# A change to a kernel

A Trainium2 kernel in Tile for eight cores. Each change is traced through the code before it is run; then its result is given, and at the end why.

## The inputs

From the reference program:

~~~python
D_MODEL = 1024
BATCH = 1
SEQ = 1024
DEPTH = 1
MEM_LEN = 256
POOL_WIDTH = 512
POOL_GROUPS = 4
POOL_GROUP_DIM = POOL_WIDTH // POOL_GROUPS
POOL_WINDOWS = (2, 4, 8, 16)
MEM_HEADS = 4
MEM_HEAD_DIM = 128
MEM_WIDTH = MEM_HEADS * MEM_HEAD_DIM
RWKV_HEAD_DIM = 64
RWKV_WIDTH = D_MODEL
RWKV_HEADS = RWKV_WIDTH // RWKV_HEAD_DIM
DECAY_LORA = 64
ICLR_LORA = 64
VRES_LORA = 32
GATE_LORA = 128
RWKV_COLS = 3 * RWKV_WIDTH + DECAY_LORA + ICLR_LORA + GATE_LORA
N_BRANCH = 3
OFF_Q = POOL_WIDTH
OFF_RWKV = OFF_Q + MEM_WIDTH
OFF_GATE = OFF_RWKV + RWKV_COLS
IN_COLS = OFF_GATE + N_BRANCH * D_MODEL
D_FF = 2816
CONV_WIDTH = 3
NORM_EPS = 1e-6
LNX_EPS = 64e-5
L2_EPS = 1e-12
kernel_name = "hybrid_pool_rwkv7_memxattn_convffn"
~~~

## The kernel

This version passes the check below. Parts that the changes do not touch are left out, as marked.

~~~python
import concourse.bass as bass
import concourse.tile as tile
from concourse import mybir
from concourse.kernels.custom_comms.mesh import tile_mesh_allgather_device, tile_mesh_alltoall_device
BF = mybir.dt.bfloat16
F32 = mybir.dt.float32
I32 = mybir.dt.int32
U8 = mybir.dt.uint8
AL = mybir.AluOpType
AF = mybir.ActivationFunctionType
AX = mybir.AxisListType
S = 1024
D = 1024
OFF_Q = 512
OFF_R = 1024
OFF_G = 4352
DFF = 2816
CDEC = 0.6065306597126334
ALL = [list(range(8))]
# ... lines 20 to 36 left out
def kernel(tc: tile.TileContext, ins: dict, outs: list) -> None:
    nc = tc.nc
    mm = nc.tensor.matmul
    V = nc.vector
    A = nc.scalar
    G = nc.gpsimd
    cst = tc.alloc_tile_pool(name="cst", bufs=1)
    mnp = tc.alloc_tile_pool(name="mnp", bufs=1)
    pd = tc.alloc_tile_pool(name="pd", bufs=2, space=bass.MemoryType.PSUM)
    psm = tc.alloc_tile_pool(name="psm", bufs=2, space=bass.MemoryType.PSUM)
    pg = tc.alloc_tile_pool(name="pg", bufs=2, space=bass.MemoryType.PSUM)
    OFFS = dict(hA=0, hB=9216, wr=18432, wl=30720, wq=49472, wp=57664, mem=65856, wkv=69952)
    o_ = 34816
    for n_, sz in (("kva", 4096), ("vm", 2048), ("pr", 2048), ("prT", 2048), ("qT", 1024), ("kvo", 512), ("mn", 2048)):
        OFFS[n_] = o_
        o_ += sz
    assert o_ <= 49472
    o_ = 72000
    for n_, sz in (("mT", 4096), ("hp", 2368), ("zp", 2368), ("ic", 2080), ("s2", 2368), ("s4", 1792), ("pool_t", 1056)):
        OFFS[n_] = o_
        o_ += sz
# ... lines 58 to 64 stand in the diff
    SL = [sb0 + i * 2080 for i in range(13)]
    nb = SL[12] + 2080
    for n_, sz in (("AR", 4096), ("Bt", 2048), ("ke", 2048), ("Kt", 2048), ("GT", 2048), ("Arb", 2048), ("Aak", 2048), ("Ark", 2048),
                   ("X0", 2048), ("XT0", 2048), ("MT", 2048), ("RP", 2048), ("TPa", 2048), ("TPb", 2048),
                   ("vtok", 2048), ("btok", 2048), ("ktok", 2048), ("SS", 2176), ("wdec", 256), ("wgu", 256), ("WC", 64)):
        OFFS[n_] = nb
        nb += sz
    RE = nb
# ... lines 73 to 79 stand in the diff
    for n_, sz in (("tgs", 6272), ("tgr", 6272), ("m0", 2112)):
        OFFS[n_] = o_
# ... lines 82 to 91 stand in the diff
    assert o_ <= 65856
    OFFS["ofl"] = OFFS["mg"]
    OFFS["ob"] = OFFS["og"]
    o_ = TG
    for n_, sz in (("act", 5632), ("c0", 3072), ("c1", 3072), ("d0", 1024)):
        OFFS[n_] = o_
        o_ += sz
    OFFS["d1"] = o_
    o_ += 1024
    def T(name, shape, dt, off=None, **kw):
        return mnp.tile(list(shape), dt, name=name, offset=OFFS[name] if off is None else off, **kw)
# ... lines 103 to 108 left out
    def side(name, shape=(128, 512), dt=F32, tag=None):
        if tag is None:
            if split[0]:
                tag = "g"
            else:
                turn[0] ^= 1
                tag = "gt"[turn[0]]
        return pg.tile(list(shape), dt, name=name, tag=tag, bufs=1)
# ... lines 117 to 127 stand in the diff
    prA = cst.tile([9, 128], BF, name="prA")
    prD = cst.tile([79, 128], BF, name="prD")
    prB = cst.tile([88, 128], BF, name="prB")
    prC = cst.tile([47, 128], BF, name="prC")
    wdec = T("wdec", [128, 128], BF)
# ... lines 133 to 190 stand in the diff
    for p in range(2):
        G.iota(rowi[p * 64:p * 64 + 64, :], pattern=[[0, 64]], base=0, channel_multiplier=1)
# ... lines 193 to 198 left out
    V.scalar_tensor_tensor(cblk[:], bones[:], -1.0 / 64, ident[:], AL.mult, AL.add)
    hone = cst.tile([128, 2], BF, name="hone")
    G.memset(hone[:], 0.0)
    G.memset(hone[0:64, 0:1], 1.0)
# ... lines 203 to 210 stand in the diff
    V.tensor_tensor(xori[:], rowi[:], coli[:], AL.bitwise_xor)
    m_up = cst.tile([128, 64], U8, name="m_up")
# ... lines 213 to 217 left out
    lowf = T("lowf", [128, 64], F32, RB + 768)
# ... lines 219 to 245 left out
    halfneg = cst.tile([128, 1], F32, name="halfneg")
# ... lines 247 to 260 left out
    steps = []
    late = []
    cur = [None]
    def flush():
        while late:
            late.pop(0)()
    def fill(n=1):
# ... lines 268 to 279 left out
    def whole(n=1):
        flush()
        for _ in range(n):
            if cur[0] is None and not steps:
                return
            g_ = cur[0] or steps.pop(0)()
            cur[0] = None
            for _ in g_:
                pass
            flush()
# ... lines 290 to 293 left out
    def keepwarm(n, name):
        d_ = one(name)
        for _ in range(n):
            mm(d_[:], zer[:, 0:128], zer[:], start=True, stop=True)
    junk = cst.tile([128, 1024], BF, name="junk")
    ss = cst.tile([128, 16], F32, name="ss")
    rsx = cst.tile([128, 16], F32, name="rsx")
    prm = cst.tile([128, 88], F32, name="prm")
    prg = cst.tile([128, 8], F32, name="prg")
    warm = cst.tile([128, 4], F32, name="warm")
    def table(func):
        A.activation(warm[:, 0:1], onesb[:, 0:1], func)
# ... lines 306 to 311 stand in the diff
    hown = cst.tile([128, 8, 128], BF, name="hown")
    hA = T("hA", [128, 9, 4, 128], BF)
    hB = T("hB", [128, 9, 4, 128], BF)
    hk = lambda k: (hA if k < 4 else hB)
    G.memset(hA[:, 0, :, 110:128], 0.0)
    G.memset(hB[:, 0, :, 110:128], 0.0)
    ic = T("ic", [128, 4, 130], F32)
    tio = cst.tile([128, 130], F32, name="tio")
    G.iota(tio[:], pattern=[[1, 130]], base=-1, channel_multiplier=0, allow_small_or_imprecise_dtypes=True)
    ptab = cst.tile([128, 8], F32, name="ptab")
    G.iota(ptab[:], pattern=[[128, 8]], base=0, channel_multiplier=0, allow_small_or_imprecise_dtypes=True)
    pcol = cst.tile([128, 2], F32, name="pcol")
# ... lines 324 to 327 left out
    sg65 = T("sg65", [128, 16, 65], F32)
    G.memset(sg65[:, :, 0:1], 0.0)
    lz = T("lz", [128, 8, 256], BF)
    lzo = cst.tile([128, 256], BF, name="lzo")
# ... lines 332 to 336 left out
    with tc.collective(replica_groups=ALL, shared_outs=[hA8, hB8, lz[:]], sems=3) as cc:
        incs = []
        for kh in range(2):
            px = one(f"px8{kh}")
            for k in range(4):
                kq = 4 * kh + k
                mm(px[:, k * 128:(k + 1) * 128], xo[:, kq * 128:(kq + 1) * 128], dgx[:], start=True, stop=True)
            V.tensor_tensor(hown[:, 4 * kh:4 * kh + 4, :], px[:].rearrange("p (k c) -> p k c", k=4),
                            prg[:, 4 * kh:4 * kh + 4].unsqueeze(2).to_broadcast([128, 4, 128]), AL.mult)
            incs.append(cc.remote_dma_broadcast_einops((hA8, hB8)[kh], hown[:, 4 * kh:4 * kh + 4, :].rearrange("p k c -> p (k c)"),
                                                       remote_sem=cc.sems[kh], repeat="R p c -> S p R c"))
        plz = side("plz")
# ... lines 349 to 355 stand in the diff
        for sem_, inc_, t_ in zip(cc.sems, incs, (hA8, hB8, lz[:])):
            cc.wait_inc(sem_, inc_, acquire=[t_])
# ... lines 358 to 363 stand in the diff
    prd = cst.tile([128, 48], F32, name="prd")
    V.tensor_scalar(prd[:, 0:5], prm[:, 0:5], -1.0, 1.0, AL.mult, AL.add)
    V.tensor_scalar(prd[:, 5:7], prm[:, 5:7], 0.5, None, AL.mult)
    V.tensor_scalar(prd[:, 7:8], prm[:, 7:8], -1.0, None, AL.mult)
    V.tensor_scalar(prd[:, 8:9], prm[:, 8:9], 0.5, None, AL.mult)
# ... lines 369 to 404 stand in the diff
        pcv = side("pcv", (128, 1024), BF)
        nc.tensor.transpose(pcv[:, 0:88], prB[:], ident[0:88, 0:88])
        nc.tensor.transpose(pcv[:, 88:135], prC[:], ident[0:47, 0:47])
        nc.tensor.transpose(pcv[:, 136:215], prD[:], ident[0:79, 0:79])
        V.tensor_copy(prm[:, 9:88], pcv[:, 136:215])
        V.tensor_copy(cvw[:, 0:132], pcv[:, 0:132])
        V.tensor_scalar(prd[:, 24:27], pcv[:, 132:135], 0.5, None, AL.mult)
# ... lines 412 to 429 stand in the diff
    def s_gate(b_, half):
        def run():
            p_ = side(f"pgt{b_}{half}")
            for k in range(8):
                mm(p_[:], wr[:, k, 3 + b_, :], hk(k)[:, 1 + 4 * half:5 + 4 * half, k % 4, :], start=(k == 0), stop=(k == 7))
                yield
            def ev():
                A.activation(tgs[:, 4 * half:4 * half + 4, b_, 2:130], p_[:].rearrange("p (r c) -> p r c", r=4), AF.Tanh, scale=0.5, bias=prd[:, 24 + b_:25 + b_])
                if (b_, half) == (2, 1):
                    G.tensor_copy(tgs[:, 1:8, :, 0:2], tgs[:, 0:7, :, 128:130])
                    tgr = W["tgr"] = T("tgr", [128, 8, 3, 130], BF)
                    tile_mesh_alltoall_device(tc, tgr[:].rearrange("p r b c -> p r (b c)"), tgs[:].rearrange("p r b c -> p r (b c)"), replica_groups=ALL)
# ... lines 442 to 454 left out
    def s_q():
# ... lines 456 to 462 left out
    def s_vm():
# ... lines 464 to 470 left out
    def s_sc(g2):
        def run():
# ... lines 473 to 477 left out
            def ev():
                V.tensor_reduce(mx[:, 2 * g2:2 * g2 + 2], pss[:].rearrange("p (a b) -> p a b", a=2), AX.X, AL.max)
                V.tensor_scalar(mx[:, 2 * g2:2 * g2 + 2], mx[:, 2 * g2:2 * g2 + 2], -sc, None, AL.mult)
                for i in range(2):
                    hh = 2 * g2 + i
                    A.activation(pr[:, hh, :], pss[:, i * 256:(i + 1) * 256], AF.Exp, scale=sc, bias=mx[:, hh:hh + 1],
                                 accum_out=sme[:, hh:hh + 1])
                if g2 == 1:
                    V.reciprocal(sme[:], sme[:])
                    for hh in range(4):
                        V.tensor_scalar(pr[:, hh, :], pr[:, hh, :], sme[:, hh:hh + 1], None, AL.mult)
            late.append(ev)
        return run
    def s_pt():
# ... lines 492 to 497 left out
    def s_po():
# ... lines 499 to 504 left out
        def ev():
            A.activation(oT[:, :, 2:130], po[:].rearrange("p (a b) -> p a b", a=4), AF.Copy)
            G.tensor_copy(hx[:, 0:8].rearrange("p (a b) -> p a b", b=2), oT[:, :, 128:130])
            G.tensor_copy(hx[:, 8:24].rearrange("p (a b) -> p a b", b=2), xT[:, :, 128:130])
            tile_mesh_allgather_device(tc, hxr[:, 1:9, :], hx[:], "R p c -> S p R c", replica_groups=ALL)
# ... lines 510 to 518 left out
    def s_zp(g2):
        def run():
# ... lines 521 to 527 left out
            def ev():
# ... lines 529 to 541 left out
    def s_mix(g2):
        def run():
            pmx = side(f"pmx{g2}")
            for i in range(2):
                mm(pmx[:, i * 130:(i + 1) * 130], plw[:, 2 * g2 + i, :], pool_t[:, 2 * g2 + i, :], start=True, stop=True)
            yield
            def ev():
                for i in range(2):
                    g = 2 * g2 + i
                    A.activation(mix[:, g, :], pmx[:, i * 130:(i + 1) * 130], AF.Identity, scale=prm[:, 16 + g:17 + g], bias=prd[:, 12 + g:13 + g])
            late.append(ev)
        return run
    mtp = cst.tile([128, 2, 3, 130], BF, name="mtp")
    CB = [(0, 3), (3, 3), (6, 2)]
    def s_m0(c0, cn, br):
        def run():
            wt, rh = ((W["wpp"], mix), (W["wpm"], oT))[br]
# ... lines 559 to 562 left out
            for i in range(cn):
                for g in range(4):
                    mm(p_[:, i * 130:(i + 1) * 130], wt[:, g, (c0 + i) * 128:(c0 + i + 1) * 128], rh[:, g, :], start=(g == 0), stop=(g == 3))
                yield
            def ev():
                V.scalar_tensor_tensor(mtp[:, br, 0:cn, :], W["tgr"][:, c0:c0 + cn, 2 * br, :], 1.0, p_[:, 0:cn * 130].rearrange("p (a b) -> p a b", a=cn), AL.add, AL.mult)
                if br == 1:
                    G.tensor_tensor(m0[:, c0:c0 + cn, :], mtp[:, 0, 0:cn, :], mtp[:, 1, 0:cn, :], AL.add)
            late.append(ev)
        return run
    gfpost = cst.tile([128, 1024], BF, name="gfpost")
# ... lines 574 to 583 stand in the diff
        wdma(out=t[:], in_=ins["w_ffn_down"][0, 256 * j:256 * (j + 1)].rearrange("(k p) c -> p k c", p=128))
        wdw[2 * j] = t[:, 0, :]
        wdw[2 * j + 1] = t[:, 1, :]
    zps = {}
    HS = [slice(0, 512), slice(512, 1024)]
    def zmm(t, half, kh):
        if t not in zps:
            zps[t] = big(f"z{t}")
# ... lines 592 to 599 stand in the diff
    def lmix(t, z, t1):
        src = lz[:, :, t * 128:t * 128 + 128]
        z3 = z[:].rearrange("p (r c) -> p r c", r=8)
        t3 = t1[:].rearrange("p (r c) -> p r c", r=8)
        V.scalar_tensor_tensor(z3[:, :, 1:128], src[:, :, 0:127], prm[:, t:t + 1], t3[:, :, 1:128], AL.mult, AL.add)
        V.scalar_tensor_tensor(z3[:, 1:8, 0:1], src[:, 0:7, 127:128], prm[:, t:t + 1], t3[:, 1:8, 0:1], AL.mult, AL.add)
        V.tensor_copy(z[:, 0:1], t1[:, 0:1])
    def s_load(lst, last=False):
        for wn, src, n in lst:
            wt = W[wn] = T(wn, [128, n, 1024], BF)
            for i in range(n // 2):
                wdma(out=wt[:, 2 * i:2 * i + 2, :], in_=ins[src][0, 256 * i:256 * i + 256].rearrange("(k p) c -> p k c", p=128))
        if last:
# ... lines 613 to 631 stand in the diff
        y = cst.tile([128, n], F32, name=name + "y")
        t = cst.tile([128, n], F32, name=name + "t")
        yb = T(name + "b", [128, n, 64], BF)
        ops = [lambda: V.tensor_scalar(x[:], src, eps, None, AL.add),
               lambda: V.tensor_scalar(y[:].bitcast(I32), x[:].bitcast(I32), -0.5, float(0x5F3759DF), AL.mult, AL.add)]
        for _ in range(2):
# ... lines 638 to 647 left out
    def head_bcast(ps, yb, t0, n):
        for i in range(n):
            mm(ps[:, i * 128:(i + 1) * 128], yb[:, (t0 + i) * 2:(t0 + i) * 2 + 2, :].rearrange("p a b -> p (a b)"), ident[:],
               start=True, stop=True)
        return ps
    zk, zrr, zv = (T(f"zr{t}", [128, 1024], BF) for t in (2, 3, 4))
    zl = T("zr0", [128, 1024], BF)
    t1l = T("t1_0", [128, 1024], F32)
# ... lines 656 to 662 stand in the diff
    lmix_t1(0, t1l)
# ... lines 664 to 670 stand in the diff
    zmm(3, 1, 0)
    zmm(3, 0, 1)
    mix_rows(2, zk, t1k)
    tw = T("tw", [128, 1024], F32)
    ta = T("ta", [128, 1024], F32)
    cum = T("cum", [128, 16, 65], F32)
# ... lines 677 to 679 left out
    for i, sl in enumerate(HS):
# ... lines 681 to 683 left out
    def twx(i):
        sl = HS[i]
# ... lines 686 to 704 left out
    for i, sl in enumerate(HS):
        pa = side(f"pa{i}")
# ... lines 707 to 731 stand in the diff
    A.activation(Wi[:], cum[:, :, 1:65], AF.Exp, scale=CDEC)
    WC = T("WC", [128, 16], F32)
# ... lines 734 to 745 stand in the diff
    Aak = T("Aak", [128, 2, 8, 64], BF)
    Ark = T("Ark", [128, 2, 8, 64], BF)
# ... lines 748 to 774 left out
    cpX(0)
    cpG(0)
# ... lines 777 to 784 stand in the diff
    vtok = T("vtok", [128, 8, 2, 64], BF)
    AZ = T("AZ", [128, 2, 8, 2, 64], BF)
# ... lines 787 to 789 left out
    bon = T("bon", [128, 1024], BF)
    gg = T("gg", [128, 1024], BF)
    sgd = T("sgd", [128, 1024], BF)
    def tok_mm(src_of, name):
        ps = side(name, (128, 1024), BF)
        for tt in range(8):
# ... lines 796 to 805 stand in the diff
    def u_K(h, i):
        ps = side(f"gK{h}{i}")
# ... lines 808 to 812 left out
        else:
            def ev():
                A.activation(Ark[:, h], q8(ps[:]), AF.Copy)
                G.tensor_tensor(Ark[:, h], Ark[:, h], bc8(mb_upe), AL.mult)
            late.append(ev)
    def u_v(half):
        pv = side(f"pv{half}")
        for t_ in range(4):
            tt = 4 * half + t_
            mm(pv[:, t_ * 128:(t_ + 1) * 128], zv[:, tt * 128:(tt + 1) * 128], cblk[:], start=True, stop=True)
        late.append(lambda: A.activation(vtok[:, 4 * half:4 * half + 4].rearrange("p q h v -> p (q h v)"), pv[:], AF.Copy))
    def u_b():
        ps = tok_mm(lambda tt: Bt[:, 2 * tt:2 * tt + 2, :].rearrange("p c t -> p (c t)"), "ptb")
        V.tensor_copy(btok[:], ps)
    def u_k():
        ps = tok_mm(lambda tt: Kt[:, 2 * tt:2 * tt + 2, :].rearrange("p c t -> p (c t)"), "ptk")
        V.tensor_copy(ktok[:], ps)
    def u_z(h):
        pz = side(f"pz{h}")
        for q, p in units:
            mm(pz[rows(p), q * 64:(q + 1) * 64], Aak[rows(p), h, q, :], vtok[rows(p), q, h, :], start=True, stop=True)
        late.append(lambda: A.activation(AZ[:, h, :, 1, :], q8(pz[:]), AF.Copy))
# ... lines 835 to 838 left out
    def b_gate():
        A.activation(sgd[:], zg[:], AF.Tanh, scale=0.5)
        G.tensor_scalar(sgd[:], sgd[:], 0.5, 0.5, AL.mult, AL.add)
    def b_lmix():
# ... lines 843 to 845 left out
    pbs = {}
    def b_gmm(half):
        sl = HS[half]
        pgu = side(f"pgu{half}")
        mm(pgu[:], wgu[:], sgd[:, sl], start=True, stop=True)
# ... lines 851 to 857 stand in the diff
        V.tensor_tensor(bon[:, sl], pbs[half][:, 256 * i:256 * i + 256], zv[:, sl], AL.mult)
    def b_bon2(qt):
        sl = slice(256 * qt, 256 * qt + 256)
        V.scalar_tensor_tensor(bon[:, sl], bon[:, sl], prm[:, 11:12], gg[:, sl], AL.add, AL.mult)
    def b_bonh(half):
        b_bmm(half)
        b_bon(half, 0)
        b_bon(half, 1)
# ... lines 866 to 875 stand in the diff
            pt = one(f"pt{k}{h}")
            for q, p in units:
# ... lines 878 to 881 left out
        flush()
        for u in midA[k]:
# ... lines 884 to 898 left out
        flush()
        for u in midB[k]:
            u()
    PQ = T("PQ", [128, 2, 8, 2, 64], BF)
    for h in range(2):
        pq = pd.tile([128, 8, 2, 64], F32, name=f"pq{h}", tag="d")
        for q, p in units:
# ... lines 906 to 913 stand in the diff
    pM = pd.tile([128, 2, 8, 64], F32, name="pM", tag="d")
    for p in range(2):
        mm(pM[:, p], ident[:], bc8(m_eq), start=True, stop=False)
    for h in range(2):
        for q, p in units:
            mm(pM[rows(h), p, q, :], PQ[rows(p), h, q, 0, :], btok[rows(p), q, h, :], start=False, stop=(q == 7))
    pN = pd.tile([128, 2, 8, 64], F32, name="pN", tag="d")
    for h in range(2):
        for q, p in units:
            mm(pN[rows(h), p, q, :], btok[rows(p), q, h, :], PQ[rows(p), h, q, 1, :], start=True, stop=False)
            mm(pN[rows(h), p, q, :], ktok[rows(p), q, h, :], vtok[rows(p), q, h, :], start=False, stop=True)
    for qh in range(2):
        qs = slice(4 * qh, 4 * qh + 4)
        A.activation(MT[:, :, qs, :], pM[:, :, qs, :], AF.Copy)
# ... lines 928 to 941 stand in the diff
        for q, p in units:
            mm(pY[rows(h), p, q, :], PQ[rows(p), h, q, 1, :], Arb[rows(p), h, q, :], start=True, stop=False)
            mm(pY[rows(h), p, q, :], vtok[rows(p), q, h, :], Ark[rows(p), h, q, :], start=False, stop=True)
        if h:
            for p in range(2):
                A.activation(Yb[:, :, p, :], pY[:, p], AF.Copy)
    yo = T("yo", [128, 8, 130], BF)
# ... lines 949 to 956 left out
    def tail_a(hf):
        sl = HS[hf]
        V.tensor_tensor(y[:, sl], pYa[hf], Yb[:, 4 * hf:4 * hf + 4].rearrange("p q a t -> p (q a t)"), AL.add)
        A.activation(ysq[:, sl], y[:, sl], AF.Square)
    def tail_b(hf):
        pvv[hf] = side(f"pvv{hf}", tag="t")
        for tt in range(4):
            mm(pvv[hf][:, tt * 2:tt * 2 + 2], ysq[:, 512 * hf + tt * 128:512 * hf + (tt + 1) * 128], hmean[:], start=True, stop=True)
    def tail_g(hf):
        sl = HS[hf]
        V.tensor_tensor(yg[:, sl], y[:, sl], ggw[:, sl], AL.mult)
    def tail_c(hf):
        pby = side(f"pby{hf}", tag="t")
        head_bcast(pby, nyb[hf], 0, 4)
        sl = HS[hf]
        V.tensor_tensor(y1[:, sl], yg[:, sl], pby[:], AL.mult)
    def tail_d(hf):
        sl = HS[hf]
        V.tensor_tensor(yo[:, 4 * hf:4 * hf + 4, 2:130], y1[:, sl].rearrange("p (r c) -> p r c", r=4),
                        bon[:, sl].rearrange("p (r c) -> p r c", r=4), AL.add)
    def t_newton():
        nyb[0], o_ = newton_ops(pvv[0][:, 0:8], 8, 64e-5, "ny0")
        nops.extend(o_)
    def n2():
# ... lines 981 to 988 stand in the diff
            pS = one(f"pS{c}")
            for h in range(2):
                mm(pS[rows(h), 0:64], MT[rows(h), p, q, :], SS[rows(h), c, :], start=True, stop=True)
            V.scalar_tensor_tensor(SS[:, c + 1, :], pS[:, 0:64], WC[:, c:c + 1], NW[:, p, q, :], AL.mult, AL.add)
        if c == 3:
            intra_y(1)
# ... lines 995 to 997 left out
        if c >= 3:
            for cc in ((1, 2, 3) if c == 3 else (c,)):
                qq, pp = divmod(cc, 2)
                for h in range(2):
                    o_ = pYa[cc // 8][rows(h), (cc % 8) * 64:(cc % 8 + 1) * 64]
                    mm(o_, SS[rows(h), cc, :], RP[rows(h), pp, qq, :], start=True, stop=False)
                    mm(o_, SS[rows(h), cc, :], AR[rows(h), 1, cc, :], start=False, stop=True)
        for u in acts.get(c, []):
# ... lines 1006 to 1026 stand in the diff
    steps += m0steps
    drain()
# ... lines 1029 to 1036 stand in the diff
        load_dn(j)
    m0, wpr, wo = W["m0"], W["wpr"], W["wo"]
    pO = [pd.tile([128, 1024], F32, name="pO", tag="d"), side("pO2", tag="t")]
# ... lines 1040 to 1073 left out
    for i in range(2):
        sl = slice(4 * i, 4 * i + 4)
# ... lines 1076 to 1085 left out
    for j in range(11):
        cv = []
        for gv in range(2):
# ... lines 1089 to 1102 left out
        for half in range(2):
            sl = slice(half * 512, half * 512 + 512)
# ... lines 1105 to 1108 left out
    for k in range(8):
        nc.tensor.transpose(px1[:, k * 128:(k + 1) * 128], x1[:, k, 2:130], ident[:])
    xrow = T("xrow", [128, 1024], BF, OFFS["x1g"])
    A.activation(xrow[:], px1[:], AF.Copy)
    A.activation(junk[:], pF[:], AF.Square, accum_out=ss[:, 11:12])
    rs3 = rstd1(ss[:, 11:12], "rs3", 1024, 1e-6)
    ofl = T("ofl", [128, 1024], F32)
# ... lines 1116 to 1122 stand in the diff
        p_.release()
~~~

## The check

Each version is built for the chip and then run in the instruction-level simulator with its race detector on. The run must end, and the outputs must be finite and agree with the reference within bounds. A version can fail by a data race, a semaphore race, a deadlock, NaN or inf, wrong values, a read of memory that it has not written, or a refusal by the build. The simulator fills memory that was never written with NaN and refuses most reads of bytes that still belong to an earlier tile. Tile gives a tile its slot at its first write; tiles of one tag take their slots in the order in which the code first writes them, while other ready work may be reordered; a deadlock over slots is found when the kernel is built.

## Change 1, to the kernel above

~~~diff
--- before.py
+++ after.py
@@ -58,7 +58,7 @@
     assert o_ <= 88384, o_
     OFFS["s8"] = OFFS["mT"]
     OFFS["s16"] = OFFS["mT"] + 1216
-    OFFS.update(wpr=0, wo=16384, wpp=49472, wpm=57664)
+    OFFS.update(wpr=49472, wo=65856, wpp=33088, wpm=41280)
     RB = 88384
     FS = [RB + i * 4160 for i in range(4)]
     sb0 = RB + 4 * 4160
@@ -73,7 +73,7 @@
     OFFS.update({"zr0": SL[0], "zr1": SL[1], "zr2": SL[2], "zr3": SL[3], "zr4": SL[4], "lor": SL[5], "sgd": SL[6],
                  "msk65": SL[7], "W65": SL[8], "Wi": SL[9], "fk": SL[10], "na": SL[11], "kk": SL[12], "sq": SL[10], "nkb": SL[8],
                  "ny0b": SL[9], "ny1b": SL[9] + 1024, "ggw": SL[5], "b1": SL[1], "rkr": SL[10], "gg": SL[11], "y": SL[12], "ysq": SL[3], "yg": FS[0], "y1": FS[0] + 2080,
-                 "bon": SL[2], "tw": FS[1], "ta": FS[0], "sg65": FS[2], "cum": FS[3], "NW": FS[2], "Yb": FS[3], "AZ": FS[0], "PQ": FS[1],
+                 "bon": SL[2], "zraw": FS[1], "tw": FS[1], "ta": FS[0], "sg65": FS[2], "cum": FS[3], "NW": FS[2], "Yb": FS[3], "AZ": FS[0], "PQ": FS[1],
                  "t1_0": FS[0], "t1_1": SL[7], "t1_2": OFFS["vtok"], "t1_3": OFFS["Arb"], "t1_4": FS[2]})
     o_ = (RE + 63) // 64 * 64
     TG = o_
@@ -82,10 +82,10 @@
         o_ += sz
     OFFS["lz"] = OFFS["tgr"] + 2304
     OFFS["yo"] = SL[0]
-    UPO = [65856, 74048, 33088, 41280] + [RB + 8192 * i for i in range(7)]
-    WDO = [RB + 7 * 8192 + 2048 * i for i in range(12)] + [2048 * i for i in range(10)]
+    UPO = [0, 8192, 16384, 24576] + [RB + 8192 * i for i in range(7)]
+    WDO = [RB + 7 * 8192 + 2048 * i for i in range(12)] + [49472 + 2048 * i for i in range(10)]
     assert WDO[11] + 2048 <= RE, (WDO[11], RE)
-    o_ = 49472
+    o_ = 33088
     for n_, sz in (("mg", 2112), ("sqo", 2112), ("og", 2112), ("x1", 2112), ("x1g", 2112), ("h2", 2112)):
         OFFS[n_] = o_
         o_ += sz
@@ -117,11 +117,12 @@
     w_in = ins["w_in"][0]
     mu = ins["mu_shift"]
     prG = cst.tile([8, 128], BF, name="prG")
-    nc.sync.dma_start(out=prG[:], in_=ins["norm_mix_pre"][0].rearrange("(r c) -> r c", c=128))
     wr = T("wr", [128, 8, 6, 128], BF)
     wl = T("wl", [128, 8, 2, 128], BF)
     xo = cst.tile([128, 1024], BF, name="xo")
     nc.sync.dma_start(out=xo[:], in_=ins["x"][0])
+    nc.sync.dma_start(out=wl[:].rearrange("p k t c -> p k (t c)"), in_=w_in[:, OFF_R + 3072:OFF_R + 3328].rearrange("(k p) c -> p k c", p=128))
+    nc.sync.dma_start(out=prG[:], in_=ins["norm_mix_pre"][0].rearrange("(r c) -> r c", c=128))
     pid_s = nc.sync.partition_id()
     def ldw(t, off):
         nc.sync.dma_start(out=wr[:, :, t, :], in_=w_in[:, bass.ds(pid_s * 128 + off, 128)].rearrange("(k p) c -> p k c", p=128))
@@ -133,58 +134,44 @@
     wgu = T("wgu", [128, 128], BF)
     rc = lambda ap: ap.rearrange("(r c) -> r c", c=128)
     dma = nc.sync.dma_start
-    dma(out=wl[:].rearrange("p k t c -> p k (t c)"), in_=w_in[:, OFF_R + 3072:OFF_R + 3328].rearrange("(k p) c -> p k c", p=128))
+    ldw(0, OFF_R + 1024)
+    dma(out=prA[2:5, :], in_=mu[0, 0:3072].rearrange("(j c) -> j c", c=1024)[:, bass.ds(pid_s * 128, 128)])
     for i, n in enumerate(["w0", "a0", "k_k", "k_a"]):
-        nc.scalar.dma_start(out=prA[5 + i:6 + i, :], in_=ins[n][:, :])
-    nc.scalar.dma_start(out=prA[0:2, :], in_=rc(mu[0, 3072:3328]))
-    ldw(0, OFF_R + 1024)
-    for j, t in ((1, 2), (0, 3), (2, 4)):
-        dma(out=prA[t:t + 1, :], in_=mu[0:1, bass.ds(pid_s * 128 + j * 1024, 128)])
-    mem = T("mem", [128, 2, 1024], BF)
-    dma(out=mem[:], in_=ins["mem"][0].rearrange("(t p) c -> p t c", p=128))
+        dma(out=prA[5 + i:6 + i, :], in_=ins[n][:, :])
+    dma(out=prA[0:2, :], in_=rc(mu[0, 3072:3328]))
     dma(out=wdec[0:64, :], in_=ins["w_up_decay"][0])
     dma(out=wdec[64:128, :], in_=ins["w_up_a"][0])
-    dma(out=prD[11:19, :], in_=rc(ins["mem_norm"]))
-    dma(out=prC[44:47, :], in_=ins["gate_b"][0])
-    ldw(1, OFF_R)
     dma(out=prD[0:1, :], in_=ins["r_k"].rearrange("a h n -> a (h n)"))
     dma(out=prD[1:2, :], in_=ins["ln_x_w"][:, :])
     dma(out=prD[2:3, :], in_=ins["ln_x_b"][:, :])
     dma(out=prD[3:7, :], in_=rc(ins["pool_b"][0]))
     dma(out=prD[7:11, :], in_=rc(ins["pool_scale"][0]))
+    dma(out=prD[11:19, :], in_=rc(ins["mem_norm"]))
     dma(out=prD[19:27, :], in_=rc(ins["norm_mix_post"][0]))
     dma(out=prD[27:35, :], in_=rc(ins["norm_ffn_pre"][0]))
     dma(out=prD[35:79, :], in_=rc(ins["conv_b"][0]))
     dma(out=prB[:], in_=ins["conv_w"][0, 0:2, :].rearrange("j (r c) -> (j r) c", c=128))
     dma(out=prC[0:44, :], in_=rc(ins["conv_w"][0, 2, :]))
+    dma(out=prC[44:47, :], in_=ins["gate_b"][0])
     dma(out=wgu[:], in_=ins["w_up_g"][0])
-    ldw(2, OFF_R + 2048)
     chain = []
-    def wdma(out, in_):
+    SYNC = mybir.DependencyInfo(mybir.DependencyClass.Sync, mybir.DependencyReason.DATA)
+    def wdma(out, in_, after=None):
         i_ = nc.sync.dma_start(out=out, in_=in_)
+        if after is not None:
+            tc.add_manual_dep(i_.ins, after.ins.name, SYNC, reason="keep this load behind an exchange")
         if len(chain) >= 3:
-            tc.add_manual_dep(i_.ins, chain[-3].ins.name, mybir.DependencyInfo(mybir.DependencyClass.Sync, mybir.DependencyReason.DATA),
+            tc.add_manual_dep(i_.ins, chain[-3].ins.name, SYNC,
                               reason="bound the loads in flight ahead of an exchange")
         chain.append(i_)
-    wkv = T("wkv", [128, 8, 128], BF)
-    wdma(out=wkv[:], in_=ins["w_mem_kv"][0].rearrange("(k p) c -> p k c", p=128))
-    wq = T("wq", [128, 8, 512], BF)
-    wp = T("wp", [128, 8, 512], BF)
-    def ldg(b_):
-        wdma(out=wr[:, :, 3 + b_, :], in_=w_in[:, bass.ds(pid_s * 128 + (OFF_G + 1024 * b_), 128)].rearrange("(k p) c -> p k c", p=128))
-    for b_ in range(3):
-        ldg(b_)
-    for t_, o_ in ((wq, OFF_Q), (wp, 0)):
-        for i in range(2):
-            wdma(out=t_[:, 4 * i:4 * i + 4], in_=w_in[512 * i:512 * i + 512, o_:o_ + 512].rearrange("(k p) c -> p k c", p=128))
-    plw = cst.tile([128, 4, 128], BF, name="plw")
-    wdma(out=plw[:], in_=ins["pool_w"][0].rearrange("g c d -> c g d"))
     ET = mybir.EngineType
     msched = tc.manual_schedule(engines={ET.PE, ET.DVE, ET.Activation, ET.Pool})
     msched.__enter__()
     ident = cst.tile([128, 128], BF, name="ident")
     onesb = cst.tile([128, 128], BF, name="onesb")
     G.memset(onesb[:], 1.0)
+    zer = cst.tile([128, 512], BF, name="zer")
+    G.memset(zer[:], 0.0)
     G.affine_select(out=ident[:], in_=onesb[:], pattern=[[-1, 128]], compare_op=AL.is_equal, fill=0.0, base=0, channel_multiplier=1)
     rowi = T("rowi", [128, 64], I32, RB + 0)
     coli = T("coli", [128, 64], I32, RB + 256)
@@ -203,8 +190,6 @@
     G.memset(hone[64:128, 1:2], 1.0)
     hmean = cst.tile([128, 2], BF, name="hmean")
     V.tensor_scalar(hmean[:], hone[:], 1.0 / 64, None, AL.mult)
-    zer = cst.tile([128, 512], BF, name="zer")
-    G.memset(zer[:], 0.0)
     epst = cst.tile([128, 1], F32, name="epst")
     G.memset(epst[:], 1e-6)
     xori = T("xori", [128, 64], I32, RB + 512)
@@ -306,6 +291,7 @@
     table(AF.Abs_reciprocal_sqrt)
     A.activation(junk[:], xo[:], AF.Square, accum_out=ss[:, 8:9])
     A.activation(rsx[:, 8:9], ss[:, 8:9], AF.Abs_reciprocal_sqrt, scale=1.0 / 1024, bias=epst[:])
+    keepwarm(7, "wu0")
     pG = side("pG", (128, 1024), BF)
     nc.tensor.transpose(pG[:, 0:8], prG[:], ident[0:8, 0:8])
     V.tensor_copy(prg[:], pG[:, 0:8])
@@ -349,7 +335,7 @@
         for t in range(2):
             for k in range(8):
                 mm(plz[:, t * 128:(t + 1) * 128], wl[:, k, t, :], hown[:, k, :], start=(k == 0), stop=(k == 7))
-        A.activation(lzo[:], plz[:, 0:256], AF.Copy)
+        lzc = A.activation(lzo[:], plz[:, 0:256], AF.Copy)
         G.memset(msk65[:], 1.0)
         G.memset(msk65[:, :, 0:1], 0.0)
         incs.append(cc.remote_dma_broadcast_einops(lz[:], lzo[:], remote_sem=cc.sems[2], repeat="R p c -> S p R c"))
@@ -358,6 +344,24 @@
     TP += [idfill(f"TP{k}", OFFS["TPa" if k % 2 else "TPb"]) for k in range(1, 3)]
     for g in range(4):
         G.memset(ic[:, g, 17:130], 1.0 / (2 << g))
+    for t_, o_ in ((1, OFF_R), (2, OFF_R + 2048)):
+        wdma(out=wr[:, :, t_, :], in_=w_in[:, bass.ds(pid_s * 128 + o_, 128)].rearrange("(k p) c -> p k c", p=128), after=lzc)
+    def ldg(b_):
+        wdma(out=wr[:, :, 3 + b_, :], in_=w_in[:, bass.ds(pid_s * 128 + (OFF_G + 1024 * b_), 128)].rearrange("(k p) c -> p k c", p=128))
+    wq = T("wq", [128, 8, 512], BF)
+    wp = T("wp", [128, 8, 512], BF)
+    ldg(0)
+    mem = T("mem", [128, 2, 1024], BF)
+    wdma(out=mem[:], in_=ins["mem"][0].rearrange("(t p) c -> p t c", p=128))
+    ldg(1)
+    for t_, o_ in ((wq, OFF_Q), (wp, 0)):
+        for i in range(2):
+            wdma(out=t_[:, 4 * i:4 * i + 4], in_=w_in[512 * i:512 * i + 512, o_:o_ + 512].rearrange("(k p) c -> p k c", p=128))
+    wkv = T("wkv", [128, 8, 128], BF)
+    wdma(out=wkv[:], in_=ins["w_mem_kv"][0].rearrange("(k p) c -> p k c", p=128))
+    plw = cst.tile([128, 4, 128], BF, name="plw")
+    wdma(out=plw[:], in_=ins["pool_w"][0].rearrange("g c d -> c g d"))
+    ldg(2)
     pA = side("pA", (128, 1024), BF)
     nc.tensor.transpose(pA[:, 0:9], prA[:], ident[0:9, 0:9])
     V.tensor_copy(prm[:, 0:9], pA[:, 0:9])
@@ -369,36 +373,13 @@
     V.tensor_scalar(prd[:, 9:10], prm[:, 8:9], -0.5, 1.0, AL.mult, AL.add)
     mT = T("mT", [128, 8, 256], BF)
     dmt = [T(f"dm{t}", [128, 128], BF, OFFS["mn"] + 256 * t) for t in range(2)]
-    for t in range(2):
-        A.activation(junk[:], mem[:, t, :], AF.Square, accum_out=ss[:, 9 + t:10 + t])
-    A.activation(rsx[:, 9:11], ss[:, 9:11], AF.Abs_reciprocal_sqrt, scale=1.0 / 1024, bias=epst[:])
     hp = T("hp", [128, 8, 146], BF)
     V.tensor_copy(hp[:, :, 18:146], hown[:])
-    for t in range(2):
-        V.tensor_scalar(dmt[t][:], ident[:], rsx[:, 9 + t:10 + t], None, AL.mult)
     xT = cst.tile([128, 8, 130], BF, name="xT")
     pxo = side("pxo", (128, 1024), BF)
     for k in range(8):
         nc.tensor.transpose(pxo[:, k * 128:(k + 1) * 128], xo[:, k * 128:(k + 1) * 128], ident[:])
     V.tensor_copy(xT[:, :, 2:130], pxo[:].rearrange("p (k c) -> p k c", k=8))
-    for t in range(2):
-        for kh in range(2):
-            pm = side(f"pm{t}{kh}")
-            for k in range(4):
-                kq = 4 * kh + k
-                mm(pm[:, k * 128:(k + 1) * 128], mem[:, t, kq * 128:(kq + 1) * 128], dmt[t][:], start=True, stop=True)
-            mo_ = mT[:, 4 * kh:4 * kh + 4, t * 128:(t + 1) * 128]
-            if kh:
-                V.tensor_copy(mo_, pm[:].rearrange("p (k c) -> p k c", k=4))
-            else:
-                A.activation(mo_, pm[:].rearrange("p (k c) -> p k c", k=4), AF.Copy)
-    pid_v = nc.vector.partition_id()
-    V.tensor_copy(pcol[:, 0:1], ptab[:, bass.ds(pid_v, 1)])
-    V.tensor_scalar(pcol[:, 1:2], pcol[:, 0:1], 1.0, None, AL.min)
-    for g in range(4):
-        V.tensor_scalar(ic[:, g, 0:17], tio[:, 0:17], pcol[:, 0:1], float(2 << g), AL.add, AL.min)
-    V.tensor_scalar(ic[:, :, 0:17], ic[:, :, 0:17], 1.0, None, AL.max)
-    V.reciprocal(ic[:, :, 0:17], ic[:, :, 0:17])
     cvw = cst.tile([128, 136], F32, name="cvw")
     bonr = cst.tile([128, 128], BF, name="bonr")
     def late_params():
@@ -412,18 +393,48 @@
         V.tensor_tensor(prd[:, 12:16], prm[:, 12:16], prm[:, 16:20], AL.mult)
         V.tensor_scalar(prd[:, 16:24], prm[:, 28:36], 0.5, None, AL.mult)
         V.tensor_scalar(bonr[:], bones[:], prm[:, 9:10], None, AL.mult)
+    pid_v = nc.vector.partition_id()
+    V.tensor_copy(pcol[:, 0:1], ptab[:, bass.ds(pid_v, 1)])
+    V.tensor_scalar(pcol[:, 1:2], pcol[:, 0:1], 1.0, None, AL.min)
+    for g in range(4):
+        V.tensor_scalar(ic[:, g, 0:17], tio[:, 0:17], pcol[:, 0:1], float(2 << g), AL.add, AL.min)
+    V.tensor_scalar(ic[:, :, 0:17], ic[:, :, 0:17], 1.0, None, AL.max)
+    V.reciprocal(ic[:, :, 0:17], ic[:, :, 0:17])
+    late_params()
     kvo = T("kvo", [128, 256], BF)
     kva = T("kva", [128, 8, 256], BF)
-    def s_kv():
+    def s_kv0():
+        for t in range(2):
+            A.activation(junk[:], mem[:, t, :], AF.Square, accum_out=ss[:, 9 + t:10 + t])
+        rm = cst.tile([128, 2], F32, name="rm")
+        G.tensor_scalar(rm[:], ss[:, 9:11], 1.0 / 1024, 1e-6, AL.mult, AL.add)
+        G.tensor_tensor(rm[:], rm[:], halfneg[:].to_broadcast([128, 2]), AL.pow)
+        for t in range(2):
+            V.tensor_scalar(dmt[t][:], ident[:], rm[:, t:t + 1], None, AL.mult)
+        return
+        yield
+    def s_kv1():
+        for t in range(2):
+            for kh in range(2):
+                pm = side(f"pm{t}{kh}")
+                for k in range(4):
+                    kq = 4 * kh + k
+                    mm(pm[:, k * 128:(k + 1) * 128], mem[:, t, kq * 128:(kq + 1) * 128], dmt[t][:], start=True, stop=True)
+                mo_ = mT[:, 4 * kh:4 * kh + 4, t * 128:(t + 1) * 128]
+                if kh:
+                    V.tensor_copy(mo_, pm[:].rearrange("p (k c) -> p k c", k=4))
+                else:
+                    A.activation(mo_, pm[:].rearrange("p (k c) -> p k c", k=4), AF.Copy)
+        return
+        yield
+    def s_kv2():
         pkv = side("pkv")
         for k in range(8):
             mm(pkv[:, 0:256], wkv[:, k, :], mT[:, k, :], start=(k == 0), stop=(k == 7))
-            if k % 2:
-                yield
-        def ev():
-            A.activation(kvo[:], pkv[:, 0:256], AF.Copy)
-            tile_mesh_allgather_device(tc, kva[:], kvo[:], "R p c -> S p R c", replica_groups=ALL)
-        late.append(ev)
+        A.activation(kvo[:], pkv[:, 0:256], AF.Copy)
+        tile_mesh_allgather_device(tc, kva[:], kvo[:], "R p c -> S p R c", replica_groups=ALL)
+        return
+        yield
     tgs = T("tgs", [128, 8, 3, 130], BF)
     W = {}
     G.memset(tgs[:, 0, :, 0:2], 0.0)
@@ -574,10 +585,10 @@
     upw = [None] * 11
     wdw = [None] * 22
     wup = ins["w_ffn_up"][0]
-    def load_up(j):
+    def load_up(j, after=None):
         t = T(f"up{j}", [128, 8, 2, 256], BF, UPO[j])
         for gv in range(2):
-            wdma(out=t[:, :, gv, :], in_=wup[:, gv * DFF + j * 256:gv * DFF + (j + 1) * 256].rearrange("(k p) c -> p k c", p=128))
+            wdma(out=t[:, :, gv, :], in_=wup[:, gv * DFF + j * 256:gv * DFF + (j + 1) * 256].rearrange("(k p) c -> p k c", p=128), after=after)
         upw[j] = t
     def load_dn(j):
         t = T(f"dn{j}", [128, 2, 1024], BF, WDO[2 * j])
@@ -592,8 +603,9 @@
         for k in range(4 * kh, 4 * kh + 4):
             mm(zps[t][:, half * 512:(half + 1) * 512], wr[:, k, t - 2, :], hk(k)[:, 1 + 4 * half:5 + 4 * half, k % 4, :],
                start=(k == 0), stop=(k == 7))
+    PM = {2: 3, 3: 2}
     def mix_rows(t, z, t1):
-        V.scalar_tensor_tensor(z[:, 1:1024], zps[t][:, 0:1023], prm[:, t:t + 1], t1[:, 1:1024], AL.mult, AL.add)
+        V.scalar_tensor_tensor(z[:, 1:1024], zps[t][:, 0:1023], prm[:, PM[t]:PM[t] + 1], t1[:, 1:1024], AL.mult, AL.add)
         V.tensor_copy(z[:, 0:1], t1[:, 0:1])
     def lmix_t1(t, t1):
         A.activation(t1[:].rearrange("p (r c) -> p r c", r=8), lz[:, :, t * 128:t * 128 + 128], AF.Copy, scale=prd[:, t:t + 1])
@@ -613,19 +625,7 @@
             wdma(out=gfpost[:], in_=ins["norm_ffn_post"][0:1, :].to_broadcast([128, 1024]))
         return
         yield
-    def s_loadA():
-        return s_load((("wpp", "w_proj_pool", 4), ("wpm", "w_proj_mem", 4)))
-    def s_loadB():
-        return s_load((("wpr", "w_proj_rwkv", 8), ("wo", "w_o", 8)), True)
-    def s_load1(js):
-        def run():
-            for j in js:
-                load_up(j)
-            return
-            yield
-        return run
-    steps += [s_gate(0, 0), s_kv, s_gate(0, 1), s_gate(1, 0), s_gate(1, 1), s_gate(2, 0), s_gate(2, 1), s_loadB,
-              s_q, s_zp(0), s_vm, s_sc(0), s_sc(1), s_zp(1), s_loadA, s_pt, s_po, s_mix(0), s_mix(1), s_load1((0, 1, 2, 3))]
+    steps += [s_gate(0, 0), s_gate(0, 1)]
     m0steps = [s_m0(c0, cn, br) for c0, cn in CB for br in range(2)]
     def newton_ops(src, n, eps, name):
         x = cst.tile([128, n], F32, name=name + "x")
@@ -656,7 +656,7 @@
     t1k = T("t1_2", [128, 1024], F32)
     t1r = T("t1_3", [128, 1024], F32)
     table(AF.Tanh)
-    keepwarm(6, "wu0")
+    keepwarm(3, "wu1")
     zmm(2, 0, 0)
     zmm(2, 1, 0)
     zmm(3, 0, 0)
@@ -664,7 +664,7 @@
     lmix(0, zl, t1l)
     zmm(2, 0, 1)
     zmm(2, 1, 1)
-    A.activation(t1k[:], zps[2][:], AF.Copy, scale=prd[:, 2:3])
+    A.activation(t1k[:], zps[2][:], AF.Copy, scale=prd[:, 3:4])
     lor = T("lor", [128, 1024], BF)
     A.activation(lor[0:64, :], zl[0:64, :], AF.Tanh)
     G.tensor_copy(lor[64:128, :], zl[64:128, :])
@@ -707,25 +707,11 @@
         mm(pa[:], wdec[64:128, :], lor[64:128, sl], start=True, stop=True)
         A.activation(ta[:, sl], pa[:], AF.Tanh, scale=0.5, bias=prd[:, 6:7])
     G.tensor_scalar(na[:], ta[:], -0.5, -0.5, AL.mult, AL.add)
-    A.activation(t1r[:], zps[3][:], AF.Copy, scale=prd[:, 3:4])
-    late_params()
-    V.tensor_copy(hp[:, 0:4, 0:18], hA[:, bass.ds(pid_v, 1), :, 110:128].rearrange("p o k c -> p (o k) c"))
-    V.tensor_copy(hp[:, 4:8, 0:18], hB[:, bass.ds(pid_v, 1), :, 110:128].rearrange("p o k c -> p (o k) c"))
+    A.activation(t1r[:], zps[3][:], AF.Copy, scale=prd[:, 2:3])
     mix_rows(3, zrr, t1r)
-    whole(1)
+    for _ in steps.pop(0)():
+        pass
     pbk = [head_bcast(one(f"pbk{i}"), nkb, 4 * i, 4) for i in range(2)]
-    z4 = []
-    t1v = T("t1_4", [128, 1024], F32)
-    for half in range(2):
-        z_ = side(f"z4{half}")
-        for k in range(8):
-            mm(z_[:], wr[:, k, 2, :], hk(k)[:, 1 + 4 * half:5 + 4 * half, k % 4, :], start=(k == 0), stop=(k == 7))
-        z4.append(z_)
-    kk = T("kk", [128, 1024], BF)
-    fk = T("fk", [128, 1024], BF)
-    V.tensor_scalar(fk[:], ta[:], prd[:, 8:9], prd[:, 9:10], AL.mult, AL.add)
-    for i, sl in enumerate(HS):
-        V.scalar_tensor_tensor(kk[:, sl], zk[:, sl], prd[:, 7:8], pbk[i][:], AL.mult, AL.mult)
     W65 = T("W65", [128, 16, 65], BF)
     A.activation(W65[:], cum[:], AF.Exp, scale=-CDEC)
     Wi = T("Wi", [128, 16, 64], BF)
@@ -734,12 +720,26 @@
     A.activation(WC[:], cum[:, :, 64], AF.Exp, scale=-CDEC)
     AR = T("AR", [128, 2, 16, 64], BF)
     G.tensor_tensor(AR[:, 1], c16(zrr[:]), W65[:, :, 1:65], AL.mult)
+    kk = T("kk", [128, 1024], BF)
+    for i, sl in enumerate(HS):
+        V.scalar_tensor_tensor(kk[:, sl], zk[:, sl], prd[:, 7:8], pbk[i][:], AL.mult, AL.mult)
     b1 = T("b1", [128, 1024], BF)
     V.tensor_tensor(b1[:], kk[:], na[:], AL.mult)
     V.tensor_tensor(AR[:, 0], c16(kk[:]), W65[:, :, 0:64], AL.mult)
     Bt = T("Bt", [128, 16, 64], BF)
     V.tensor_tensor(Bt[:], c16(b1[:]), Wi[:], AL.mult)
-    G.tensor_tensor(wkv[:], wkv[:], prm[:, 20:28].unsqueeze(2).to_broadcast([128, 8, 128]), AL.mult)
+    fk = T("fk", [128, 1024], BF)
+    V.tensor_scalar(fk[:], ta[:], prd[:, 8:9], prd[:, 9:10], AL.mult, AL.add)
+    zraw = T("zraw", [128, 1024], F32)
+    t1v = T("t1_4", [128, 1024], F32)
+    for half in range(2):
+        z_ = side(f"z4{half}")
+        for k in range(8):
+            mm(z_[:], wr[:, k, 2, :], hk(k)[:, 1 + 4 * half:5 + 4 * half, k % 4, :], start=(k == 0), stop=(k == 7))
+        flush()
+        A.activation(zraw[:, HS[half]], z_[:], AF.Copy)
+        A.activation(t1v[:, HS[half]], z_[:], AF.Copy, scale=prd[:, 4:5])
+    whole(1)
     ke = T("ke", [128, 1024], BF)
     Kt = T("Kt", [128, 16, 64], BF)
     Arb = T("Arb", [128, 2, 8, 64], BF)
@@ -777,8 +777,6 @@
     cpXT(0)
     cpX(1)
     cpG(1)
-    for half in range(2):
-        A.activation(t1v[:, HS[half]], z4[half][:], AF.Copy, scale=prd[:, 4:5])
     for h in range(2):
         A.activation(Arb[:, h], gBs[h][:, :, 1, :], AF.Copy)
         G.tensor_tensor(Arb[:, h], Arb[:, h], bc8(mb_upe), AL.mult)
@@ -796,10 +794,8 @@
             nc.tensor.transpose(ps[:, tt * 128:(tt + 1) * 128], src_of(tt), ident[:])
         return ps[:].rearrange("p (q h t) -> p q h t", q=8, h=2)
     def u_zv():
-        V.scalar_tensor_tensor(zv[:, 1:512], z4[0][:, 0:511], prm[:, 4:5], t1v[:, 1:512], AL.mult, AL.add)
+        V.scalar_tensor_tensor(zv[:, 1:1024], zraw[:, 0:1023], prm[:, 4:5], t1v[:, 1:1024], AL.mult, AL.add)
         V.tensor_copy(zv[:, 0:1], t1v[:, 0:1])
-        V.scalar_tensor_tensor(zv[:, 512:513], z4[0][:, 511:512], prm[:, 4:5], t1v[:, 512:513], AL.mult, AL.add)
-        V.scalar_tensor_tensor(zv[:, 513:1024], z4[1][:, 0:511], prm[:, 4:5], t1v[:, 513:1024], AL.mult, AL.add)
     def u_A():
         ps = tok_mm(lambda tt: AR[:, 0, 2 * tt:2 * tt + 2, :].rearrange("p c t -> p (c t)"), "psA")
         late.append(lambda: [A.activation(AZ[:, h, :, 0, :], ps[:, :, h, :], AF.Copy) for h in range(2)])
@@ -851,7 +847,7 @@
         A.activation(gg[:, sl], pgu[:], AF.Copy)
         A.activation(ggw[:, sl], pgu[:], AF.Copy, scale=prm[:, 10:11])
     def b_bmm(half):
-        pbs[half] = side(f"pb{half}")
+        pbs[half] = side(f"pb{half}", tag="t")
         mm(pbs[half][:], bonr[:], rkr[:, HS[half]], start=True, stop=True)
     def b_bon(half, i):
         sl = slice(512 * half + 256 * i, 512 * half + 256 * i + 256)
@@ -866,10 +862,27 @@
     def u_ke():
         V.tensor_tensor(ke[:], zk[:], fk[:], AL.mult)
         V.tensor_tensor(Kt[:], c16(ke[:]), Wi[:], AL.mult)
-    midA = {1: [u_zv], 2: [u_A], 3: [lambda: u_v(0)], 4: [u_b], 5: [u_k]}
-    midB = {1: [u_ke, lambda: whole(1)], 2: [lambda: u_K(0, 0), lambda: u_K(1, 0), lambda: whole(1)], 3: [b_lmix, lambda: u_v(1), b_gate, lambda: whole(1)],
-            4: [lambda: u_z(0), lambda: u_z(1), flush, lambda: b_gmm(0), lambda: b_gmm(1), lambda: whole(1)],
-            5: [lambda: u_K(0, 1), lambda: u_K(1, 1), flush, lambda: b_bonh(0), lambda: whole(1)]}
+    def run(*fs):
+        flush()
+        for f in fs:
+            for _ in f():
+                pass
+            flush()
+    def u_hp():
+        G.tensor_tensor(wkv[:], wkv[:], prm[:, 20:28].unsqueeze(2).to_broadcast([128, 8, 128]), AL.mult)
+        V.tensor_copy(hp[:, 0:4, 0:18], hA[:, bass.ds(pid_v, 1), :, 110:128].rearrange("p o k c -> p (o k) c"))
+        V.tensor_copy(hp[:, 4:8, 0:18], hB[:, bass.ds(pid_v, 1), :, 110:128].rearrange("p o k c -> p (o k) c"))
+    def load(*lst):
+        for wn, src, n in lst:
+            wt = W[wn] = T(wn, [128, n, 1024], BF)
+            for i in range(n // 2):
+                wdma(out=wt[:, 2 * i:2 * i + 2, :], in_=ins[src][0, 256 * i:256 * i + 256].rearrange("(k p) c -> p k c", p=128))
+    midA = {1: [], 2: [u_A], 3: [lambda: u_v(0)], 4: [u_b], 5: [u_k]}
+    midB = {1: [u_ke, u_zv, u_hp, lambda: run(s_kv0, s_q)],
+            2: [lambda: u_K(0, 0), lambda: u_K(1, 0), lambda: run(s_kv1, s_kv2)],
+            3: [lambda: u_v(1), b_lmix, b_gate, lambda: run(s_zp(0), s_zp(1)), lambda: load(("wpr", "w_proj_rwkv", 8))],
+            4: [lambda: u_z(0), lambda: u_z(1), flush, lambda: run(s_vm, s_sc(0), s_sc(1))],
+            5: [lambda: u_K(0, 1), lambda: u_K(1, 1), lambda: run(s_mix(0), s_mix(1)), lambda: load(("wo", "w_o", 8)), lambda: b_gmm(0), lambda: b_gmm(1)]}
     for k in range(1, 6):
         mk = hu(mlev[k][:], k, 0).unsqueeze(1).to_broadcast([128, 8, 32 >> k, 1 << k])
         for h in range(2):
@@ -906,8 +919,7 @@
             mm(pq[rows(p), q, :, :], XT[rows(p), h, q, :], AZ[rows(p), h, q, :, :], start=True, stop=True)
         V.tensor_copy(PQ[:, h, :, 0, :], pq[:, :, 0, :])
         A.activation(PQ[:, h, :, 1, :], pq[:, :, 1, :], AF.Copy)
-    b_bonh(1)
-    whole(1)
+    run(s_pt)
     MT = T("MT", [128, 2, 8, 64], BF)
     NW = T("NW", [128, 2, 8, 64], F32)
     WCv = WC[:].rearrange("p (q a) -> p a q", a=2)
@@ -928,14 +940,18 @@
         V.tensor_tensor(NW[:, :, qs, :], pN[:, :, qs, :], WCv[:, :, qs].unsqueeze(3).to_broadcast([128, 2, 4, 64]), AL.mult)
     SS = T("SS", [128, 17, 64], BF)
     V.tensor_copy(SS[:, 1, :], NW[:, 0, 0, :])
+    run(s_gate(1, 0))
     pR = pd.tile([128, 2, 8, 64], F32, name="pR", tag="d")
     for h in range(2):
         for q, p in units:
             mm(pR[rows(h), p, q, :], PQ[rows(p), h, q, 0, :], Arb[rows(p), h, q, :], start=True, stop=True)
     RP = T("RP", [128, 2, 8, 64], BF)
     A.activation(RP[:], pR[:], AF.Copy)
-    flush()
+    run(s_po)
+    load(("wpp", "w_proj_pool", 4), ("wpm", "w_proj_mem", 4))
+    wdma(out=gfpost[:], in_=ins["norm_ffn_post"][0:1, :].to_broadcast([128, 1024]))
     split[0] = True
+    steps += [s_gate(1, 1), s_gate(2, 0), s_gate(2, 1)]
     pY = pd.tile([128, 2, 8, 64], F32, name="pY", tag="d")
     Yb = T("Yb", [128, 8, 2, 64], F32)
     def intra_y(h):
@@ -981,8 +997,13 @@
         for _ in range(2):
             if nops:
                 nops.pop(0)()
-    acts = {1: [lambda: intra_y(0)], 4: [lambda: b_bon2(0)], 5: [lambda: b_bon2(1)], 6: [lambda: b_bon2(2)], 7: [lambda: b_bon2(3)], 8: [lambda: tail_a(0)],
-            9: [lambda: tail_b(0), lambda: tail_g(0)], 10: [t_newton, n2], 11: [n2], 12: [n2], 13: [n2, n2], 14: [lambda: tail_c(0), lambda: tail_d(0)]}
+    def early_up():
+        for j in range(2):
+            load_up(j)
+    acts = {1: [lambda: intra_y(0)], 2: [lambda: b_bmm(0), lambda: b_bon(0, 0)], 3: [lambda: b_bon(0, 1)], 4: [lambda: b_bmm(1), lambda: b_bon(1, 0)],
+            5: [lambda: b_bon(1, 1)], 6: [lambda: b_bon2(0)], 7: [lambda: b_bon2(1)], 8: [lambda: tail_a(0)],
+            9: [lambda: tail_b(0), lambda: tail_g(0)], 10: [t_newton, n2, n2], 11: [n2, lambda: b_bon2(2)], 12: [n2, lambda: b_bon2(3)], 13: [n2],
+            14: [lambda: tail_c(0), lambda: tail_d(0), early_up, lambda: table(AF.Abs_reciprocal_sqrt)]}
     for c in range(1, 16):
         q, p = divmod(c, 2)
         if c < 15:
@@ -1006,21 +1027,18 @@
             u()
         fill(2)
     tail_a(1)
-    table(AF.Abs_reciprocal_sqrt)
     tail_g(1)
     tail_b(1)
     eln = cst.tile([128, 1], F32, name="eln")
     G.memset(eln[:], 64e-5)
     nyb[1] = T("ny1b", [128, 8, 64], BF)
     A.activation(nyb[1][:], pvv[1][:, 0:8].unsqueeze(2).to_broadcast([128, 8, 64]), AF.Abs_reciprocal_sqrt, bias=eln[:])
-    fill(3)
     tail_c(1)
     tail_d(1)
     G.memset(yo[:, 0, 0:2], 0.0)
-    G.tensor_copy(yo[:, 1:8, 0:2], yo[:, 0:7, 128:130])
+    yoc = G.tensor_copy(yo[:, 1:8, 0:2], yo[:, 0:7, 128:130])
     yrecv = cst.tile([128, 8, 130], BF, name="yrecv")
     tile_mesh_alltoall_device(tc, yrecv[:], yo[:], replica_groups=ALL)
-    whole(1)
     split[0] = False
     drain()
     s_halo()
@@ -1029,8 +1047,8 @@
     table(AF.Abs_reciprocal_sqrt)
     msched.__exit__(None, None, None)
     for j in range(11):
-        if j >= 4:
-            load_up(j)
+        if j >= 2:
+            load_up(j, yoc if j == 2 else None)
         if j >= 5:
             load_dn(j - 5)
     for j in range(6, 11):
@@ -1116,7 +1134,7 @@
     ob = T("ob", [128, 1024], BF)
     V.scalar_tensor_tensor(ofl[:], pF[:], rs3[:], gfpost[:], AL.mult, AL.mult)
     V.tensor_tensor(ob[:], ofl[:], xrow[:], AL.add)
-    oall = T("oall", [128, 8, 1024], BF, 33088)
+    oall = T("oall", [128, 8, 1024], BF, 0)
     tile_mesh_allgather_device(tc, oall[:], ob[:], "R p c -> S p R c", replica_groups=ALL)
     nc.sync.dma_start(out=outs[0][0].rearrange("(r p) c -> p r c", p=128), in_=oall[:])
     for p_ in (pg, psm, pd, mnp, cst):
~~~

### Trace

1. The hunks, in diff order.
 - Offsets: `wpr=49472, wo=65856, wpp=33088, wpm=41280`. `zraw` is added at FS[1], UPO[0..3] becomes 0..24576, the late WDO entries move to 49472 up, and the `mg` group starts at 33088.
 - Parameter loads are reordered. `prA[2:5]` becomes one DMA. `mem`, `wkv`, `wq`, `wp`, `plw` and the gate loads move behind `lzc`.
 - `zer` moves up and a `keepwarm(7,...)` is added.
 - `s_kv` splits into `s_kv0/1/2`, with the mem norm on G. `late_params` moves earlier.
 - `PM` swaps the mu columns; `prd` columns 2 and 3 swap.
 - `z4` is evacuated into `zraw`/`t1v`. The midA/midB lists use `run` and `load`. `b_bmm` uses tag "t".
 - `acts` is rearranged, with `early_up` at c=14. `load_up(2, yoc)` is added and `oall` moves to 0.

2. Is a mu column mismatched? The old code put j=1 in row 2 and j=0 in row 3. `mu[0, 0:3072].rearrange("(j c) -> j c", c=1024)` puts j=0,1,2 in rows 2,3,4. Slot 0 of `wr`, which `zmm` reads for t=2, is loaded from `OFF_R + 1024`, the block that went with j=1. `PM[2]=3` and `scale=prd[:, 3:4]` both pick j=1 for it. For t=3, `PM[3]=2` and `prd[:, 2:3]` pick j=0. v keeps column 4. prA rows 0:2, 2:5 and 5..8 cover all nine that the transpose reads. prD is covered from 0 to 78, prC from 0 to 46. Consistent.

3. Is something read before its first write? `zer` is memset ahead of the first `keepwarm`. `late_params()` is called after `cvw` and `bonr` exist and after all the prD/prB/prC DMAs. `halfneg` is a named fp32 tile made earlier. `rm` is written by `G.tensor_scalar` from `ss[:, 9:11]`, whose two columns the Square accumulators have just filled. The G operands are all SBUF, as the Trainium skill's GPSIMD page requires. `wkv` is scaled by `prm[:, 20:28]` in `u_hp` at k=1; 9+11=20 is mem_norm. `s_kv2` reads it at k=2. The order holds.

4. Do the new weight offsets cover a live tile?
 - `wpr` is 49472..65856, on `wq` and `wp`. `s_q` runs at k=1 and both `s_zp` in k=3, before `load(("wpr",...))` in the same list.
 - `wo` is 65856..82240, on mem, wkv, mT (also s8, s16), hp, zp and most of ic (80832..82912). Its load follows `run(s_mix(0), s_mix(1))` at k=5; pool_t lies higher.
 - mT shares bytes with s8 and s16; `s_kv2` (k=2) precedes `s_zp` (k=3).
 - `wpp`/`wpm`, 33088..49472, cover the tail of wl, then kva, vm, pr, prT, qT, kvo and mn. They load after `run(s_po)`, which flushes its late part.
 No printed reader of an old tile follows.

5. `early_up` writes 0..16384, where hA (0..9216) and hB (9216..18432) live, while three gates still in `steps` read them. Can a gate matmul be emitted after that? Each `s_gate` yields 8 times, with a ninth resume that queues `ev`. `acts` run before `fill(2)` in each trip, so c=14 has 13×2=26 resumes behind it. If a finishing resume uses a slot: gate (1,1) takes 1..9, (2,0) takes 10..18, (2,1) issues its eight matmuls at 19..26. The last matmul reading `hk(k)` is out exactly at trip 13. Only `ev` remains, and it reads PSUM and tgs. The body of `fill` is left out; a fill that skips the ending resume would be faster. The margin is zero but it fits. The hp copies from hA are at k=1.

6. PSUM tags around z4. `s_gate(0,0)` leaves `ev` in `late`, with its tile on one side tag, say a. z40 takes b. The first loop trip then calls `flush()`, so a is read, and copies z40 out. z41 takes a, and is copied out. `whole(1)` gives pgt01 b, already read. No tag is rewritten before its reader is emitted.

7. `zraw` takes FS[1], 4096 of 4160 bytes. `tw` there feeds the decay before, in lines left out; PQ is first written after the k loop. `u_zv` reads zraw and t1v at k=1, and `u_v(0)` needs zv at k=3. t1v at FS[2] follows sg65, whose scan gives `cum`, already used by W65; NW comes after. The single `scalar_tensor_tensor` over 1..1023 replaces three pieces and handles column 512 through zraw[511]. Both tensor inputs are SBUF at partition 0, so the Vector quadrant rule is met.

8. Tag "t" in the scan: b_bmm(0) at c=2 is last read at c=3; b_bmm(1) at 4, read at 5; `tail_b(0)` at 9, with its reader queued by `t_newton` at 10; `tail_c(0)` at 14. Gates use "g" under `split`. bon needs gg, written at k=5. Quarters 0 and 1 are done at c=6 and 7 ahead of `tail_d(0)`; quarters 2 and 3 at 11 and 12 ahead of `tail_d(1)`. rkr's writer is left out; `b_lmix` still runs in k=3. bon at SL[2] overlays zk, last read by `u_ke` at k=1.

9. Late reuse: dn6..dn10 lie at 49472..69952, on wpr and 4096 bytes of wo, and are emitted before the wpr/wo reads. These loads are outside the manual engines, and a slot is given at first write, so they wait for the release. Nothing the wpr or wo consumers need is waiting on them: the up loads come ahead of them in code. `mg`..`h2` end at 45760, on wpp/wpm, dead after the m0 steps. `oall` at 0..16384 overlays up0 and up1, consumed before `ob`.

10. Waits: `after=lzc` makes the load of `wr` slots 1 and 2 depend on an ACT copy that itself needs only xo, wl, slot-independent work and the broadcast. None of those reads a load emitted later. `yoc` depends on `tail_d` and earlier work. Removing `whole(1)` after the yo exchange leaves `drain()` ahead of `s_halo()`, so the tgr exchange is still emitted before m0, in the same order on all cores. No cycle appears.

11. `s_kv0`, `s_kv1` and `s_kv2` have `return` before `yield`, so they are generators, and `run` exhausts them. Square, Tanh and the reciprocal root may alternate on ACT; the Trainium skill's ScalarE page says a back-end pass places a table load before each activation that needs one. That affects time only.

12. No fault is found. The riskiest new access is the up0/up1 load over hA/hB at c=14, closed by the resume count of 26 in step 5 with no slack, through a partly hidden `fill`. Next is `wo` over the pool buffers, closed by its place after `s_mix`. A pass is forecast.

Verdict before the run: it passes the check (chance of passing: 73 in 100).

### Result

The version passed the check.

## Why change 1 passed

A near version deadlocked:

~~~text
concourse.bass_interp.DeadlockException: Deadlock detected!
Tile pb0_1802 (needed by I-1803, InstMatmult from kernel.py::851) is waiting for a slot of tag 'g' of pool 'pg' (bufs=1); all of that tag's slots are held by pgt11_1795.
Tile up0_2017 (needed by I-2018, InstDMACopy from kernel.py::160) is waiting for a slot of tag 'offset=0 bytes=8192 bufs=1 align_bytes=32' of pool 'mnp' (bufs=1); live tiles on the bytes of that tag's free slots: hA_244.
Tile up1_2020 (needed by I-2021, InstDMACopy from kernel.py::160) is waiting for a slot of tag 'offset=8192 bytes=8192 bufs=1 align_bytes=32' of pool 'mnp' (bufs=1); live tiles on the bytes of that tag's free slots: hA_244, hB_245.
[cut]
~~~

From that version to this one:

~~~diff
--- before.py
+++ after.py
@@ -848,5 +848,5 @@
         A.activation(ggw[:, sl], pgu[:], AF.Copy, scale=prm[:, 10:11])
     def b_bmm(half):
-        pbs[half] = side(f"pb{half}")
+        pbs[half] = side(f"pb{half}", tag="t")
         mm(pbs[half][:], bonr[:], rkr[:, HS[half]], start=True, stop=True)
     def b_bon(half, i):
~~~

The rule, printed in `side`: once `split[0]` is True, every tile asked for without a tag gets tag `"g"`, which has `bufs=1`. The three gates still in `steps` then share that one slot.

`b_bmm(0)` now runs at c=2, inside the scan. `fill(2)` at the end of c=1 has already begun `s_gate(1, 1)`. Its body is left out, but the message confirms `pgt11_1795` holds the slot. That gate has eight matmuls and a late `ev`; those not yet issued come after `pb0` in the code. PE is under `tc.manual_schedule`, so they cannot overtake it.

In the near version `side(f"pb{half}")` asked for `"g"`: `pb0_1802` waits for `pgt11`, whose remaining matmuls stand behind `pb0`. The `up0`/`up1` entries follow from this: the unfinished gates still read `hA` and `hB`.

`tag="t"` breaks the cycle. In the scan, `"t"` serves `pb0` (read at c=2 and 3), `pb1` (4 and 5), `pvv0` (written at 9, read at 10) and `pby0` (14), each read before the next.

In the kernel before the change, `b_bonh(0)` and `b_bonh(1)` came before `split[0] = True`, so the tags alternated and no half-issued gate held the only slot.

On a chip. No chip run of this version is shown, and a pass in the simulator leaves that open.

The trace in hindsight. The forecast was right. Step 8 decided it: it listed each user of `"t"` in the scan with its reader and put the gates on `"g"`. It did not say that `pb0` on `"g"` would wait behind a half-issued gate, so the central hazard closed without being named.

Step 10 is false in "needs only xo, wl, slot-independent work and the broadcast": `lzc` reads `plz`, made from `wl` and `hown`; `hown` also needs `prg`, and the `lz` broadcast comes after `lzc`.

Step 5's 26 resumes recount correctly, but rest on the left-out body of `fill`; the pass settles that the `hA`/`hB` reuse builds. Steps 3 (the fill of `halfneg`), 7 (the scan) and 8 (the writer of `rkr`) also rested on left-out lines.

To carry over. When work moves into a stretch where a default tag resolves to a single slot, check whether a tile of that tag is half-issued there. If its remaining matmuls come later on an engine with fixed order, a new tile written on that engine cannot get the slot; another tag is one cure, and finishing the half-issued tile first is another.
